# A change to a kernel

A Trainium2 kernel in raw Bass. Each change is traced through the code before it is run; then its result is given, and at the end why.

## The inputs

From the reference program:

~~~python
D_MODEL = 1024
BATCH = 1
SEQ = 128
DEPTH = 2
DEC_BATCH = 1
DEC_SEQ = 128
PAST_LEN = 128
GRID_W = 64
N_EVEN = (DEPTH + 1) // 2
N_ODD = DEPTH // 2
N_HEADS_A = D_MODEL // 256
HEAD_DIM_A = 64
VAL_DIM_A = 2 * HEAD_DIM_A
MIX_A = N_HEADS_A * VAL_DIM_A
QK_W = N_HEADS_A * 2 * HEAD_DIM_A
SG_GROUPS = 4
SG_CHUNK = 128
SG_DIM = (D_MODEL - MIX_A) // SG_GROUPS
MIX_B = SG_GROUPS * SG_DIM
IN_W = 2 * QK_W + MIX_A + 2 * MIX_B
POOL_WINDOWS = (2, 4, 8, 16)
POOL_DIM = D_MODEL // len(POOL_WINDOWS)
N_EXPERTS = 16
N_EXPERT_GROUPS = 4
EXPERTS_PER_GROUP = N_EXPERTS // N_EXPERT_GROUPS
TOP_K = 2
D_FF_EXPERT = D_MODEL // 2
ROPE_BASE = 10000.0
Q_BLOCK = 128
N_MOD = 6
EPS = 1e-6
kernel_name = 'hybrid_diffusion_prefix_trunk_step'
~~~

The reference program's inputs, by name, type and shape:

~~~text
x_prompt: float32 [1, 128, 1024]
x_sample: float32 [1, 128, 1024]
cache_k: float32 [1, 1, 128, 4, 2, 64]
cache_v: float32 [1, 1, 128, 4, 128]
c: float32 [1, 1024]
c_ctx: float32 [1024]
norm1_g: float32 [2, 1024]
norm2_g: float32 [2, 1024]
w_ada: float32 [2, 1024, 6144]
b_ada: float32 [2, 6144]
w_in: float32 [1, 1024, 2560]
w_out: float32 [1, 1024, 1024]
q_norm_g: float32 [1, 64]
k_norm_g: float32 [1, 64]
lam_q1: float32 [1, 64]
lam_k1: float32 [1, 64]
lam_q2: float32 [1, 64]
lam_k2: float32 [1, 64]
subln_g: float32 [1, 128]
sg_w: float32 [1, 4, 128, 128]
sg_b: float32 [1, 4, 128]
pool_w: float32 [1, 4, 256, 256]
pool_scale: float32 [1, 1024]
router_w: float32 [1024, 16]
router_b: float32 [16]
w_gate: float32 [2, 16, 1024, 512]
w_up: float32 [2, 16, 1024, 512]
w_down: float32 [2, 16, 512, 1024]
~~~

## The kernel

This version passes the check below. Parts that the changes do not touch are left out, as marked.

~~~python
from contextlib import ExitStack
import math
import numpy as np
import concourse.bass as bass
from concourse import mybir
F32 = mybir.dt.float32
I32 = mybir.dt.int32
BF16 = mybir.dt.bfloat16
ALU = mybir.AluOpType
ACT = mybir.ActivationFunctionType
AX_X = mybir.AxisListType.X
P = 128
D = 1024
KD = D // P
NS = 2
H, DH = 4, 64
NE = 16
FF = 512
KF = FF // P
CAP = 64
NTILE = NS * P // CAP
SLOT = 4096
NSLOT = 9
LAM0 = 0.8 - 0.6 * math.exp(0.0)
EPS = 1e-6
NPART = 3
BIG = 1.0e30
GRID_W = 64
WINDOWS = (2, 4, 8, 16)
SH1, SC1, G1, SH2, SC2, G2 = range(6)
C_ID, C_UP, C_ONE, C_POOL = 0, 128, 256, 384
C_SEL = C_POOL + 4 * P
C_CMP = C_SEL + 2 * P
C_IOTA = C_CMP + NE
C_RANK = C_IOTA + NTILE * CAP
C_COS = C_RANK + 20
C_SIN = C_COS + 64
C_PART = C_SIN + 64
C_N = C_PART + NPART - 1
# ... lines 40 to 66 left out
NPAIR = NE // 2
PAIR_UNITS = 6
def ring_plan():
    filled, last = [0] * NSLOT, [None] * NSLOT
# ... lines 71 to 78 left out
        for kind, u, slot in plan:
# ... lines 80 to 83 left out
        last = [None] * NSLOT
# ... lines 85 to 87 left out
def trunk_kernel(nc, x_prompt, x_sample, cache_k, cache_v, c, c_ctx, norm1_g, norm2_g, w_ada, b_ada,
# ... lines 89 to 92 left out
    with ExitStack() as ctx:
        def sb(name, shape, dt=F32):
            return ctx.enter_context(nc.sbuf_tensor(name, shape, dt))
        def sem(name):
            return ctx.enter_context(nc.semaphore(name))
        ring = sb("ring", [P, NSLOT * SLOT])
        x = sb("x", [P, NS, D])
        h = sb("h", [P, NS, D])
        hT = sb("hT", [P, KD, NS * P])
        modp = sb("modp", [P, 3, 512], BF16)
        sel_b = sb("sel_b", [P, NS * P], BF16)
        tab = sb("tab", [P, C_N])
        gam = sb("gam", [P, D])
        bada = sb("bada", [32, 512])
        condT = sb("condT", [P, KD, 32])
        cond = sb("cond", [P, NS, KD])
        rwp = sb("rwp", [P, KD, 32])
        zero_b = sb("zero_b", [P, 512], BF16)
        rb = sb("rb", [P, NE])
        work = sb("work", [P, 3840])
        st = sb("st", [P, 9 * 8])
        rt = sb("rt", [P, 11 * 32 + 48])
        posm = sb("posm", [P, NS, NE + 2])
        gt = sb("gt", [P, NS, NE + 2])
        cnt = sb("cnt", [1, NPAIR], I32)
        vecs = sb("vecs", [P, 2 * 64 + P + 4 + 4])
        bank = [ctx.enter_context(nc.psum_tensor(f"bank{i}", [P, 512], F32)) for i in range(8)]
        def col(a, n):
            return tab[:, a:a + n]
        ident, upper, ones = col(C_ID, P), col(C_UP, P), col(C_ONE, P)
        def slot(i, n=SLOT):
            return ring[:, i * SLOT:i * SLOT + n]
        at = [4 * SLOT]
        def take(n):
            at[0] += n
            assert at[0] <= 7 * SLOT
            return ring[:, at[0] - n:at[0]]
        qk = take(2048).rearrange("p (s t n) -> p s t n", s=NS, t=2)
        vv = take(1024).rearrange("p (s n) -> p s n", s=NS)
# ... lines 132 to 144 left out
        tmp = work[:, 2048:2560]
        xs = work[:, 0:1024]
        xg = work[:, 1024:2048].rearrange("p (k s) -> p k s", k=KD)
        act = work[:, 2048:2560]
        actT = work[:, 2560:3072].rearrange("p (k s) -> p k s", k=KF)
        ysb = work[:, 2048:3072].rearrange("p (q n) -> p q n", q=2)
        STg = work[:, 3072:3328].rearrange("p (s t) -> p s t", s=NS)
        S = work[:, 3328:3584].rearrange("p (s c) -> p s c", s=NS)
        Sg = work[:, 3584:3840].rearrange("p (s c) -> p s c", s=NS)
        gate = work[:, 1024:2048].rearrange("p (q n) -> p q n", q=2)
        rest = work[:, 2048:2560]
        lgT = work[:, 3072:3328]
        rw = work[:, 3072:3200].rearrange("p (k e) -> p k e", k=KD)
        pscale = work[:, 0:1024]
        sq_junk = work[:, 2560:3584]
        hTf = hT[:, :, :].rearrange("p k t -> p (k t)")
        o_xg = hTf[:, 0:1024].rearrange("p (k s) -> p k s", k=KD)
        o_S = hTf[:, 1024:1280].rearrange("p (s c) -> p s c", s=NS)
        o_Sg = hTf[:, 1280:1536].rearrange("p (s c) -> p s c", s=NS)
        lams = work[:, 2560:2816]
        qg, kg, subg = vecs[:, 0:64], vecs[:, 64:128], vecs[:, 128:256]
        lamv, sgbT = vecs[:, 256:260], vecs[:, 260:264]
        ssq = st[:, 0:8]
        qss = st[:, 8:16]
        oss = st[:, 16:24]
        mx = st[:, 24:40].rearrange("p (s c h) -> p s c h", s=NS, c=2)
        esum = st[:, 40:56].rearrange("p (s c h) -> p s c h", s=NS, c=2)
        w_landed = [sem(f"w_landed{i}") for i in range(NSLOT)]
        first_in, attn_in, gam_in, ps_in = sem("first_in"), sem("attn_in"), sem("gam_in"), sem("ps_in")
# ... lines 174 to 188 left out
        res_ready, gate_sb, res_used, x_ready = sem("res_ready"), sem("gate_sb"), sem("res_used"), sem("x_ready")
        lgT_psum, lgT_sb = sem("lgT_psum"), sem("lgT_sb")
        logit_psum, router_exp, chosen, pos_psum, routed = (sem("logit_psum"), sem("router_exp"),
                                                            sem("chosen"), sem("pos_psum"), sem("routed"))
# ... lines 193 to 199 left out
        ovf_pe, ovf_act, ovf_dve = sem("ovf_pe"), sem("ovf_act"), sem("ovf_dve")
# ... lines 201 to 203 left out
        def expert_weights(w, l, e, n):
            flat = w.rearrange("l e (p k) f -> (l e) p (k f)", k=n)
            return flat[bass.ds(NE * l + e, 1), :, :].rearrange("a p n -> p (a n)")
# ... lines 207 to 211 left out
        def _(eng):
            def wait_used(name):
                kind, u = name
                if kind == "ada":
                    eng.wait_ge(ada_done, u // 4 + 1)
                elif kind == "win":
                    eng.wait_ge(win_psum, 2 * u + 2)
                elif kind == "wout":
                    eng.wait_ge(res_ready, u + 3)
                else:
                    eng.wait_ge(pool_done, 1)
            def unit(name):
# ... lines 224 to 227 left out
                if kind == "pool":
                    dst = slot(i, 2048).rearrange("p (m n) -> p m n", m=8)
                    eng.dma_start(dst, pool_v).then_inc(w_landed[i], 16)
                    return
                src = {"ada": lambda: ada_v[u // 12, :, :, 512 * (u % 12):512 * (u % 12) + 512],
                       "win": lambda: win_v[:, :, 512 * u:512 * u + 512],
                       "wout": lambda: wout_v[:, :, 512 * u:512 * u + 512]}[kind]()
                eng.dma_start(slot(i).rearrange("p (k n) -> p k n", k=KD), src).then_inc(w_landed[i], 16)
            def wait_expert_unit(l, n, it):
                done = (gate_done, up_done, down_done)[n % PAIR_UNITS // 2]
                eng.wait_ge(done, 3 * it + (NPAIR * l + n // PAIR_UNITS + 1))
            def load_pair(l, p, it):
                start, _, last_unit = LAYER[l]
                for j in range(PAIR_UNITS):
                    n = PAIR_UNITS * p + j
                    i = (start + n) % NSLOT
                    if n >= NSLOT:
                        wait_expert_unit(l, n - NSLOT, it)
                    elif last_unit[i]:
                        wait_used(last_unit[i])
# ... lines 248 to 251 left out
                    w, k = ((w_gate, KD), (w_up, KD), (w_down, KF))[j // 2]
                    eng.dma_start(slot(i), expert_weights(w, l, 6 * it + (2 * p + j % 2), k)).then_inc(w_landed[i], 16)
            for dst, src in ((cond[:, 0, :], c_ctx.rearrange("(p k) -> p k", k=KD)),
                             (cond[:, 1, :], c[0].rearrange("(p k) -> p k", k=KD)),
                             (bada[0:24, :], b_ada.rearrange("l (u n) -> (l u) n", n=512)),
                             (bada[24:32, :], b_ada[0].rearrange("(u n) -> u n", n=512)[0:8, :])):
                eng.dma_start(dst, src).then_inc(first_in, 16)
            eng.dma_start(tab[:, :], table[:, :]).then_inc(tab_in, 16)
            for name in first_units:
# ... lines 261 to 264 left out
            for l in range(2):
                load_pair(l, 0, 0)
                load_pair(l, 1, 0)
                with eng.Fori(0, 2) as it:
                    for p in range(2, 5):
                        load_pair(l, p, it)
                if l == 0:
                    for n, name in enumerate(second_units):
                        if n < NSLOT:
                            wait_expert_unit(0, NPAIR * PAIR_UNITS - NSLOT + n, 0)
                        unit(name)
            for s, y in enumerate((y_prompt, y_sample)):
                eng.wait_ge(x_ready, 7 + s)
                eng.dma_start(y[0], x[:, s, :]).then_inc(y_out, 16)
            eng.wait_ge(y_out, 32)
        @block.gpsimd
        def _(eng):
            eng.wait_ge(qk_ready, 3)
            eng.dma_start(state_k[0, 0].rearrange("t h c d -> t (h c d)"), qk[:, 0, 1, :]).then_inc(state_out, 16)
            eng.wait_ge(win_evac, 5)
            eng.dma_start(state_v[0, 0].rearrange("t h d -> t (h d)"), vv[:, 0, :]).then_inc(state_out, 16)
            eng.wait_ge(state_out, 32)
        def mod_unit(j, hf):
            return 2 * j + hf
        @block.tensor
        def _(eng):
            mm = nc.tensor.matmul
            def ada_batch(b, chunks=range(KD)):
                if b >= 2:
                    eng.wait_ge(mod_ready, b - 1)
                ws = []
                for g in range(4):
                    i, fill, _ = UNIT["ada", 4 * b + g]
                    eng.wait_ge(w_landed[i], 16 * fill)
                    ws.append(slot(i).rearrange("p (k n) -> p k n", k=KD))
                out = bank[6 + b % 2]
                for k in chunks:
                    for g in range(4):
                        mm(out[32 * g:32 * g + 32, :], condT[:, k, :], ws[g][:, k, :],
                           start=k == 0, stop=False, skip_group_check=True)
                if KD - 1 not in chunks:
                    return
                for g in range(4):
                    a = 4 * b + g
                    last = mm(out[32 * g:32 * g + 2 * NPART, :],
                              ident[0:32, a:a + 1].broadcast_to([32, 2 * NPART]), bada[:, :],
                              start=False, stop=True, skip_group_check=True)
                last.then_inc(ada_done, 1)
            def broadcast_mod(out, l, j, hf, s):
                u = mod_unit(j, hf)
                g = u % 4
                eng.wait_ge(mod_ready, 3 * l + u // 4 + 1)
                return mm(out, sel_b[32 * g:32 * g + 32, s * P:(s + 1) * P],
                          modp[32 * g:32 * g + 32, u // 4 % 3, :], start=True, stop=True)
            def norm_scales(n):
                for cc in range(4):
                    if cc >= 2:
                        eng.wait_ge(sc_used, 4 * n + cc - 1)
                    broadcast_mod(bank[6 + cc % 2][:, :], n // 2, 3 * (n % 2) + 1, cc % 2,
                                  cc // 2).then_inc(sc_ready, 1)
            def norm_shifts(n):
                for cc in range(4):
                    broadcast_mod(bank[cc][:, :], n // 2, 3 * (n % 2), cc % 2, cc // 2).then_inc(sh_ready, 1)
            def transpose_rows(cidx, wait_source):
                for ii in range(4 * cidx, 4 * cidx + 4):
                    s, j = (ii % 4) // 2, ii % 2
                    wait_source(s)
                    if ii >= 2:
                        eng.wait_ge(tr_done, ii - 1)
                    for kk in range(4):
                        last = nc.tensor.transpose(bank[4 + j][:, kk * P:(kk + 1) * P],
                                                   h[:, s, 4 * j + kk::KD], ident)
                    last.then_inc(tr_psum, 1)
            def residual_gates(r, l, j):
                for ri in range(4 * r, 4 * r + 4):
                    if ri % 4 >= 2:
                        eng.wait_ge(gate_sb, ri - 1)
                    broadcast_mod(bank[4 + ri % 2][:, :], l, j, ri % 2, (ri % 4) // 2).then_inc(res_ready, 1)
            def route(l):
# ... lines 344 to 364 left out
                mm(bank[6][:, 96:112], ones, m0, start=True, stop=False)
                mm(bank[6][:, 96:112], ones, m1, start=False, stop=True).then_inc(pos_psum, 1)
            def gather(src, q):
                for s in range(NS):
                    last = mm(bank[6 + q][:, :], src[:, s, :], h[:, s, 512 * q:512 * q + 512],
                              start=s == 0, stop=s == NS - 1)
                return last
            def gathered_transposes():
                for k in range(KD):
                    last = nc.tensor.transpose(bank[4 + k // 4][:, (k % 4) * P:(k % 4 + 1) * P], xs[:, k::KD], ident)
                return last
            def side_by_side(out, lhs, wa, wb, nk):
                for k in range(nk):
                    for q, w in enumerate((wa, wb)):
                        last = mm(out[CAP * q:CAP * (q + 1), :], lhs[:, k, CAP * q:CAP * (q + 1)], w(k),
                                  start=k == 0, stop=k == nk - 1, skip_group_check=True)
                return last
            def project(out, lhs, slots):
                v = [slot(i).rearrange("p (k f) -> p k f", k=KD) for i in slots]
                return side_by_side(out, lhs, lambda k: v[0][:, k, :], lambda k: v[1][:, k, :], KD)
            def down(slots, q):
                v = [slot(i).rearrange("p (k d) -> p k d", k=KF) for i in slots]
                cs = slice(512 * q, 512 * q + 512)
                return side_by_side(bank[6 + q], actT, lambda k: v[0][:, k, cs], lambda k: v[1][:, k, cs], KF)
            def activation_transposes():
                for k in range(KF):
                    last = nc.tensor.transpose(bank[4][:, k * P:(k + 1) * P], act[:, k::KF], ident)
                return last
            def scatter_transposes(sg):
                for s in range(NS):
                    last = nc.tensor.transpose(bank[5][:, s * P:(s + 1) * P], sg[:, s, :], ident)
                return last
            def scatter():
                for s in range(NS):
                    for q in range(2):
                        last = mm(bank[2 * s + q][:, :], STg[:, s, :], ysb[:, q, :], start=False, stop=False,
                                  skip_group_check=True)
                return last
            def pair(l, p, it=None):
                start, filled, _ = LAYER[l]
                ln = NPAIR * l
                t = 0 if it is None else 3 * it
                first = it is None and p == 0
                slots, landed = [], []
                for j in range(PAIR_UNITS):
                    n = PAIR_UNITS * p + j
                    i = (start + n) % NSLOT
                    slots.append(i)
                    fills = filled[i] + 1 + sum((start + m) % NSLOT == i for m in range(n))
                    landed.append(16 * fills if it is None else 32 * it + 16 * fills)
                def wait_unit(*js):
                    for j in js:
                        eng.wait_ge(w_landed[slots[j]], landed[j])
                def tile(q):
                    base = 18 * (ln + p) + 6 * q + (0 if it is None else 54 * it)
                    eng.wait_ge(ovf_dve, base + 1)
                    gather(o_S, 0)
                    gather(o_S, 1).then_inc(ovf_pe, 1)
                    eng.wait_ge(ovf_dve, base + 2)
                    gathered_transposes().then_inc(ovf_pe, 1)
                    eng.wait_ge(ovf_dve, base + 3)
                    project(bank[4], o_xg, slots[0:2])
                    project(bank[5], o_xg, slots[2:4]).then_inc(ovf_pe, 1)
                    eng.wait_ge(ovf_dve, base + 4)
                    activation_transposes()
                    scatter_transposes(o_Sg).then_inc(ovf_pe, 1)
                    eng.wait_ge(ovf_dve, base + 5)
                    down(slots[4:6], 0)
                    down(slots[4:6], 1).then_inc(ovf_pe, 1)
                    eng.wait_ge(ovf_dve, base + 6)
                    scatter().then_inc(ovf_pe, 1)
                n = eng.value_load(cnt[0:1, bass.ds(t + p, 1)], min_val=0, max_val=NS * P)
                eng.wait_ge(xg_act, t + (9 * l + p + 1))
                eng.wait_ge(xg_dve, t + (9 * l + p + 1))
                with eng.If(n > CAP):
                    wait_unit(*range(PAIR_UNITS))
                    tile(0)
                    with eng.If(n > 2 * CAP):
                        tile(1)
                        tile(2)
                    with eng.Else():
                        eng.wait_ge(ovf_pe, 18 * (ln + p) + 6 + (0 if it is None else 54 * it))
                        eng.sem_inc(ovf_pe, 12)
                    eng.nop()
                with eng.Else():
                    eng.sem_inc(ovf_pe, 18)
                wait_unit(0, 1)
                project(bank[4], xg, slots[0:2]).then_inc(gate_done, 1)
                wait_unit(2, 3)
                project(bank[5], xg, slots[2:4]).then_inc(up_done, 1)
                eng.wait_ge(S_ready, t + (9 * l + p + 2))
                gather(S, 0).then_inc(gat_done, 1)
                eng.wait_ge(Sg_ready, t + (ln + p + 1))
                eng.wait_ge(act_ready, t + (ln + p + 1))
                activation_transposes().then_inc(actT_psum, 1)
                scatter_transposes(Sg).then_inc(actT_psum, 1)
                gather(S, 1).then_inc(gat_done, 1)
                wait_unit(4, 5)
                eng.wait_ge(actT_ready, t + (ln + p + 1))
                eng.wait_ge(xs_ready, 2 * t + (2 * (9 * l + p + 2) - 1))
                down(slots[4:6], 0).then_inc(down_half, 1)
                eng.wait_ge(xs_ready, 2 * t + 2 * (9 * l + p + 2))
                down(slots[4:6], 1).then_inc(down_done, 1)
                eng.wait_ge(ST_ready, t + (ln + p + 1))
                gathered_transposes().then_inc(xgT_psum, 1)
                eng.wait_ge(y_act, t + (ln + p + 1))
                eng.wait_ge(y_dve, t + (ln + p + 1))
                scatter().then_inc(scat_done, 1)
            def moe(l):
                eng.wait_ge(routed, l + 1)
                eng.wait_ge(S_ready, 9 * l + 1)
                gather(S, 0).then_inc(gat_done, 1)
                gather(S, 1).then_inc(gat_done, 1)
                eng.wait_ge(xs_ready, 2 * (9 * l + 1))
                gathered_transposes().then_inc(xgT_psum, 1)
                pair(l, 0)
                pair(l, 1)
# ... lines 482 to 525 left out
            def score(b, s, cmap, heads):
                keys, n = (kTp, P) if s == 0 else (kTs, 2 * P)
                r = slice(64 * cmap, 64 * cmap + 64)
                for q, hh in enumerate(heads):
                    last = mm(bank[b][:, q * n:(q + 1) * n], qT[r, s, hh, :], keys[r, hh, :], start=True, stop=True)
                return last
# ... lines 532 to 619 left out
        def _(eng):
            eng.dma_start(gam[:, :], norm1_g[0:1, :].broadcast_to([P, D])).then_inc(gam_in, 16)
            for dst, src in ((ck, cache_k[0, 0].rearrange("t h c d -> t (h c d)")),
                             (cv, cache_v[0, 0].rearrange("t h d -> t (h d)")),
# ... lines 624 to 633 left out
                             (rw[:, :, :], router_w.rearrange("(p k) e -> p k e", k=KD))):
                eng.dma_start(dst, src).then_inc(attn_in, 16)
            def evac(dst, b, cols=slice(0, 512)):
                return eng.activation(dst, b[:, cols], ACT.Copy)
            def evac_mod(b):
                eng.wait_ge(ada_done, b + 1)
                evac(modp[:, b % 3, :], bank[6 + b % 2]).then_inc(mod_first, 1)
            def squares(n):
                for s in range(NS):
                    if n:
                        eng.wait_ge(x_ready, 2 * (n - 1) + s + 1)
                    eng.activation(hTf[:, s * D:(s + 1) * D], x[:, s, :], ACT.Square,
                                   accum_out=ssq[:, 2 * n + s:2 * n + s + 1]).then_inc(ss_ready, 1)
            def evac_gates(r):
                for ri in range(4 * r, 4 * r + 4):
                    eng.wait_ge(res_ready, ri + 1)
                    if ri % 4 >= 2:
                        eng.wait_ge(res_used, ri - 1)
                    evac(gate[:, ri % 2, :], bank[4 + ri % 2]).then_inc(gate_sb, 1)
            def evac_transposes(cidx):
                for ii in range(4 * cidx, 4 * cidx + 4):
                    s, j = (ii % 4) // 2, ii % 2
                    eng.wait_ge(tr_psum, ii + 1)
                    eng.activation(hT[:, 4 * j:4 * j + 4, s * P:(s + 1) * P],
                                   bank[4 + j][:, :].rearrange("p (k t) -> p k t", k=4),
                                   ACT.Copy).then_inc(tr_done, 1)
            def pair(l, p, it=None):
                ln = NPAIR * l
                t = 0 if it is None else 3 * it
                n = eng.value_load(cnt[0:1, bass.ds(t + p, 1)], min_val=0, max_val=NS * P)
                def tile(q):
                    eng.wait_ge(ovf_pe, 18 * (ln + p) + 6 * q + 3 + (0 if it is None else 54 * it))
                    eng.activation(act, bank[4][:, :], ACT.Silu).then_inc(ovf_act, 1)
                with eng.If(n > CAP):
                    tile(0)
                    with eng.If(n > 2 * CAP):
                        tile(1)
                        tile(2)
                    with eng.Else():
                        eng.wait_ge(ovf_act, 3 * (ln + p) + 1 + (0 if it is None else 9 * it))
                        eng.sem_inc(ovf_act, 2)
                    eng.nop()
                with eng.Else():
                    eng.sem_inc(ovf_act, 3)
                eng.wait_ge(gate_done, t + (ln + p + 1))
                eng.activation(act, bank[4][:, :], ACT.Silu).then_inc(silu_done, 1)
                for q in range(2):
                    eng.wait_ge(gat_done, 2 * t + (2 * (9 * l + p + 1) + q + 1))
                    evac(xs[:, 512 * q:512 * q + 512], bank[6 + q]).then_inc(xs_ready, 1)
                eng.wait_ge(down_half, t + (ln + p + 1))
                evac(ysb[:, 0, :], bank[6]).then_inc(y_act, 1)
                eng.wait_ge(xgT_psum, t + (9 * l + p + 2))
                evac(work[:, 1024:1536], bank[4]).then_inc(xg_act, 1)
            def moe(l):
                eng.wait_ge(logit_psum, l + 1)
                eng.activation(rt[:, 0:32], bank[6][:, 0:32], ACT.Exp, scale=-1.0).then_inc(router_exp, 1)
                for q in range(2):
                    eng.wait_ge(gat_done, 2 * 9 * l + q + 1)
                    evac(xs[:, 512 * q:512 * q + 512], bank[6 + q]).then_inc(xs_ready, 1)
                eng.wait_ge(xgT_psum, 9 * l + 1)
                evac(work[:, 1024:1536], bank[4]).then_inc(xg_act, 1)
                eng.wait_ge(routed, l + 1)
                pair(l, 0)
                pair(l, 1)
                with eng.Fori(0, 2) as it:
                    for p in range(2, 5):
                        pair(l, p, it)
            def load_gamma(v, used):
                eng.wait_ge(gam_used, used)
                eng.dma_start(gam[:, :], v.broadcast_to([P, D])).then_inc(gam_in, 16)
            eng.wait_ge(first_in, 16 * 4)
            eng.wait_ge(zeroed, 1)
            for i in range(NPART):
                eng.activation(condT[:, :, NS * i:NS * (i + 1)].rearrange("p k s -> p s k"), cond[:, :, :],
                               ACT.Silu).then_inc(cond_ready, 1)
            eng.wait_ge(x_in, 32)
            squares(0)
# ... lines 711 to 713 left out
            for i in range(10):
                u, s = i // 2, i % 2
                eng.wait_ge(win_psum, i + 1)
                dst = (qk[:, s, 0, :], qk[:, s, 1, :], vv[:, s, :], gu[:, s, :], gv[:, s, :])[u]
                eng.activation(dst, bank[i % 2][:, :], ACT.Copy if u < 3 else ACT.Gelu_apprx_tanh).then_inc(win_evac, 1)
            load_gamma(norm2_g[0:1, :], 1)
            for i in (2, 3):
                eng.wait_ge(qkT_psum, i + 1)
                dst = qT[:, 1, :, :] if i == 2 else kTs[:, :, P:2 * P]
                eng.activation(dst, bank[2 + i][:, :].rearrange("p (h t) -> p h t", h=H), ACT.Copy).then_inc(qkT_act, 1)
            eng.wait_ge(lam_dots, 1)
            eng.activation(lamv[:, 2:4], lamv[:, 0:2], ACT.Exp).then_inc(lam_exp, 1)
# ... lines 726 to 734 left out
            for i, dst in enumerate((work[:, 0:512], work[:, 1024:1536], work[:, 1536:2048])):
                eng.wait_ge(aT_psum, i + 1)
                evac(dst, bank[i]).then_inc(aT_sb, 1)
            for s in range(NS):
                eng.wait_ge(o_psum, s + 1)
# ... lines 740 to 750 left out
            moe(0)
            eng.wait_ge(scat_done, NPAIR)
            eng.dma_start(pscale, pool_scale[0:1, :].broadcast_to([P, D])).then_inc(ps_in, 16)
            eng.wait_ge(xg_dve, 9)
            evac_gates(1)
            squares(2)
            evac_mod(3)
            for ii in range(4):
                s, j = ii // 2, ii % 2
                eng.wait_ge(dT_psum, ii + 1)
                eng.activation(hT[:, 4 * j:4 * j + 4, s * P:(s + 1) * P],
                               bank[4 + j][:, :].rearrange("p (k t) -> p k t", k=4), ACT.Copy).then_inc(dT_sb, 1)
            load_gamma(norm2_g[1:2, :], 3)
            evac_mod(4)
# ... lines 765 to 772 left out
        def _(eng):
            steps = [0]
            def chain(ins):
                steps[0] += 1
                ins.then_inc(dve_step, 1)
                eng.wait_ge(dve_step, steps[0])
            def rstd(v, n):
                w = v.shape[1]
                y, t = st[:, 56:56 + w], st[:, 64:64 + w]
                chain(eng.tensor_scalar(v, v, 1.0 / n, EPS, ALU.mult, ALU.add))
                chain(eng.tensor_scalar(t.bitcast(I32), v.bitcast(I32), 1, None, ALU.logical_shift_right))
                chain(eng.tensor_scalar(y.bitcast(I32), t.bitcast(I32), -1.0, float(0x5f3759df), ALU.mult, ALU.add))
                for i in range(3):
                    chain(eng.tensor_tensor(t, y, y, ALU.mult))
                    chain(eng.scalar_tensor_tensor(t, t, -0.5, v, ALU.mult, ALU.mult))
                    chain(eng.scalar_tensor_tensor(v if i == 2 else y, t, 1.5, y, ALU.add, ALU.mult))
            def split(b):
                eng.wait_ge(mod_first, b + 1)
                v, part = bank[6 + b % 2][:, :], modp[:, b % 3, :]
                chain(eng.scalar_tensor_tensor(rest, part, col(C_PART, 1), v, ALU.mult, ALU.add))
                chain(eng.tensor_copy(part, rest))
                eng.scalar_tensor_tensor(part, part, col(C_PART + 1, 1), rest, ALU.mult,
                                         ALU.add).then_inc(mod_ready, 1)
                eng.wait_ge(mod_ready, b + 1)
# ... lines 797 to 840 left out
            def r2(a, n=16):
                return rt[:, a:a + 2 * n].rearrange("p (s e) -> p s e", s=NS)
            def bcast(ap, shape):
                return ap.broadcast_to(shape)
            def first_of(out, v, m, w, rank, n):
                shape = [P, NS, n]
                chain(eng.tensor_reduce(m, v, axis=AX_X, op=ALU.max))
                chain(eng.tensor_tensor(w, v, m.unsqueeze(2).broadcast_to(shape), ALU.is_equal))
                chain(eng.tensor_tensor(w, w, rank.unsqueeze(1).broadcast_to(shape), ALU.mult))
                chain(eng.tensor_reduce(m, w, axis=AX_X, op=ALU.max))
                chain(eng.tensor_tensor(out, w, m.unsqueeze(2).broadcast_to(shape), ALU.is_equal))
            def route(l):
# ... lines 853 to 864 left out
                for s in range(NS):
# ... lines 866 to 869 left out
                    chain(eng.tensor_tensor(ps[:, :, 5:6], vs[:, :, 1:2], vs[:, :, 2:3], ALU.add))
                chain(eng.tensor_reduce(gs, pair, axis=AX_X, op=ALU.max))
                first_of(g1h, gs, m, w4, col(C_RANK + 16, 4), 4)
                chain(eng.tensor_copy(ing.rearrange("p s (g e) -> p s g e", g=4),
                                      g1h.unsqueeze(3).broadcast_to([P, NS, 4, 4])))
                chain(eng.tensor_tensor(sel, sel, ing, ALU.mult))
                chain(eng.tensor_scalar(ing, ing, 1.0, BIG, ALU.subtract, ALU.mult))
                chain(eng.tensor_tensor(sel, sel, ing, ALU.add))
                first_of(one1, sel, m, w16, col(C_RANK, 16), 16)
                chain(eng.scalar_tensor_tensor(sel, one1, -4.0 * BIG, sel, ALU.mult, ALU.add))
                first_of(one2, sel, m, w16, col(C_RANK, 16), 16)
                eng.tensor_tensor(mask, one1, one2, ALU.add).then_inc(chosen, 1)
                eng.wait_ge(chosen, l + 1)
                chain(eng.tensor_tensor(w16, mask, sc, ALU.mult))
                chain(eng.tensor_reduce(m, w16, axis=AX_X, op=ALU.add))
                chain(eng.reciprocal(m, m))
                chain(eng.tensor_tensor(gt[:, :, 0:NE], w16, m.unsqueeze(2).broadcast_to([P, NS, NE]), ALU.mult))
                eng.wait_ge(pos_psum, l + 1)
                pp = bank[6][:, 64:96].rearrange("p (s e) -> p s e", s=NS)
                chain(eng.scalar_tensor_tensor(w16, pp, 1.0, mask, ALU.add, ALU.mult))
                chain(eng.tensor_scalar(posm[:, :, 0:NE], w16, 1.0, None, ALU.subtract))
                eng.tensor_reduce(cnt[:, :], bank[6][0:1, 96:112].rearrange("p (a b) -> p a b", b=2), axis=AX_X,
                                  op=ALU.max).then_inc(routed, 1)
                eng.wait_ge(routed, l + 1)
            def one_hot(dst, e, q):
                shape = [P, NS, 2, CAP]
                return eng.tensor_tensor(dst.rearrange("p s (e c) -> p s e c", e=2),
                                         posm[:, :, bass.ds(e, 2)].unsqueeze(3).broadcast_to(shape),
                                         col(C_IOTA + q * CAP, CAP).unsqueeze(1).unsqueeze(1).broadcast_to(shape),
                                         ALU.is_equal)
            def pair(l, p, it=None):
                ln = NPAIR * l
                t = 0 if it is None else 3 * it
                e = 2 * p if it is None else 6 * it + 2 * p
                n = eng.value_load(cnt[0:1, bass.ds(t + p, 1)], min_val=0, max_val=NS * P)
                def tile(q):
                    base = 18 * (ln + p) + 6 * q + (0 if it is None else 54 * it)
                    one_hot(o_S, e, q + 1)
                    one_hot(o_Sg, e, q + 1)
                    eng.drain()
                    v = o_Sg.rearrange("p s (e c) -> p s e c", e=2)
                    eng.tensor_tensor(v, v, gt[:, :, bass.ds(e, 2)].unsqueeze(3).broadcast_to([P, NS, 2, CAP]),
                                      ALU.mult).then_inc(ovf_dve, 1)
                    eng.wait_ge(ovf_pe, base + 1)
                    eng.tensor_copy(xs[:, 0:512], bank[6][:, :])
                    eng.tensor_copy(xs[:, 512:1024], bank[7][:, :]).then_inc(ovf_dve, 1)
                    eng.wait_ge(ovf_pe, base + 2)
                    eng.tensor_copy(hTf[:, 0:512], bank[4][:, :])
                    eng.tensor_copy(hTf[:, 512:1024], bank[5][:, :]).then_inc(ovf_dve, 1)
                    eng.wait_ge(ovf_act, 3 * (ln + p) + q + 1 + (0 if it is None else 9 * it))
                    eng.tensor_tensor(act, act, bank[5][:, :], ALU.mult).then_inc(ovf_dve, 1)
                    eng.wait_ge(ovf_pe, base + 4)
                    eng.tensor_copy(work[:, 2560:3072], bank[4][:, :])
                    eng.tensor_copy(work[:, 3072:3328], bank[5][:, 0:256]).then_inc(ovf_dve, 1)
                    eng.wait_ge(ovf_pe, base + 5)
                    eng.tensor_copy(ysb[:, 0, :], bank[6][:, :])
                    eng.tensor_copy(ysb[:, 1, :], bank[7][:, :]).then_inc(ovf_dve, 1)
                with eng.If(n > CAP):
                    tile(0)
                    with eng.If(n > 2 * CAP):
                        tile(1)
                        tile(2)
                    with eng.Else():
                        eng.wait_ge(ovf_dve, 18 * (ln + p) + 6 + (0 if it is None else 54 * it))
                        eng.sem_inc(ovf_dve, 12)
                    eng.nop()
                with eng.Else():
                    eng.sem_inc(ovf_dve, 18)
                eng.wait_ge(gat_done, 2 * t + 2 * (9 * l + p + 1))
                one_hot(S, e + 2, 0).then_inc(S_ready, 1)
                one_hot(Sg, e, 0).then_inc(Sg_half, 1)
                eng.wait_ge(Sg_half, t + (ln + p + 1))
                v = Sg.rearrange("p s (e c) -> p s e c", e=2)
                eng.tensor_tensor(v, v, gt[:, :, bass.ds(e, 2)].unsqueeze(3).broadcast_to([P, NS, 2, CAP]),
                                  ALU.mult).then_inc(Sg_ready, 1)
                eng.wait_ge(silu_done, t + (ln + p + 1))
                eng.wait_ge(up_done, t + (ln + p + 1))
                eng.tensor_tensor(act, act, bank[5][:, :], ALU.mult).then_inc(act_ready, 1)
                eng.wait_ge(actT_psum, 2 * t + (2 * (ln + p) + 1))
                eng.tensor_copy(work[:, 2560:3072], bank[4][:, :]).then_inc(actT_ready, 1)
                eng.wait_ge(actT_psum, 2 * t + (2 * (ln + p) + 2))
                eng.tensor_copy(work[:, 3072:3328], bank[5][:, 0:256]).then_inc(ST_ready, 1)
                eng.wait_ge(down_done, t + (ln + p + 1))
                eng.tensor_copy(ysb[:, 1, :], bank[7][:, :]).then_inc(y_dve, 1)
                eng.wait_ge(xgT_psum, t + (9 * l + p + 2))
                eng.tensor_copy(work[:, 1536:2048], bank[5][:, :]).then_inc(xg_dve, 1)
            def moe(l):
                route(l)
                one_hot(S, 0, 0).then_inc(S_ready, 1)
                eng.wait_ge(xgT_psum, 9 * l + 1)
                eng.tensor_copy(work[:, 1536:2048], bank[5][:, :]).then_inc(xg_dve, 1)
                pair(l, 0)
                pair(l, 1)
                with eng.Fori(0, 2) as it:
                    for p in range(2, 5):
                        pair(l, p, it)
# ... lines 966 to 970 left out
            eng.wait_ge(tab_in, 16)
            eng.tensor_copy(sel_b[:, :], col(C_SEL, NS * P)).then_inc(sel_ready, 1)
            eng.wait_ge(cond_ready, NPART)
            norm(0, ())
            eng.wait_ge(attn_in, 16 * 13)
            eng.tensor_copy(rwp[:, :, 0:NE], rw[:, :, :]).then_inc(rw_ready, 1)
            chain(eng.tensor_tensor(lams[:, 0:128], lams[:, 0:128], lams[:, 128:256], ALU.mult))
            eng.tensor_reduce(lamv[:, 0:2], lams[:, 0:128].rearrange("p (a n) -> p a n", a=2), axis=AX_X,
# ... lines 979 to 1013 left out
            for i, dst in enumerate((qT[:, 0, :, :], kTp)):
                eng.wait_ge(qkT_psum, i + 1)
                eng.tensor_copy(dst, bank[2 + i][:, :].rearrange("p (h t) -> p h t", h=H)).then_inc(qkT_dve, 1)
            for g, (s, b0, heads) in enumerate(((0, 0, 4), (1, 2, 2), (1, 4, 2))):
                eng.wait_ge(score_psum, g + 1)
# ... lines 1019 to 1057 left out
_INS = ['x_prompt', 'x_sample', 'cache_k', 'cache_v', 'c', 'c_ctx', 'norm1_g', 'norm2_g', 'w_ada', 'b_ada',
        'w_in', 'w_out', 'q_norm_g', 'k_norm_g', 'lam_q1', 'lam_k1', 'lam_q2', 'lam_k2', 'subln_g',
        'sg_w', 'sg_b', 'pool_w', 'pool_scale', 'router_w', 'router_b', 'w_gate', 'w_up', 'w_down']
_OUTS = [(1, P, D), (1, P, D), (1, 1, P, H, 2, DH), (1, 1, P, H, 2 * DH)]
def kernel(**inputs):
# ... lines 1063 to 1068 left out
    for name in _INS:
# ... lines 1070 to 1072 left out
        args.append(nc.dram_tensor(f"in_{name}_dram", a.shape, _mybir.dt.from_np(a.dtype), kind="ExternalInput").ap())
    t = constant_table()
    arrays["in_table_dram"] = t
    args.append(nc.dram_tensor("in_table_dram", t.shape, _mybir.dt.float32, kind="ExternalInput").ap())
    for i, shape in enumerate(_OUTS):
        args.append(nc.dram_tensor(f"out_{i}_dram", shape, _mybir.dt.float32, kind="ExternalOutput").ap())
# ... lines 1079 to 1082 left out
~~~

## The check

Each version is built for the chip and then run in the instruction-level simulator with its race detector on. The run must end, and the outputs must be finite and agree with the reference within bounds. A version can fail by a data race, a semaphore race, a deadlock, NaN or inf, wrong values, a read of memory that it has not written, or a refusal by the build. The simulator fills memory that was never written with NaN and refuses most reads of bytes that still belong to an earlier tile.

## Change 1, to the kernel above

~~~diff
--- before.py
+++ after.py
@@ -114,7 +114,7 @@
         rt = sb("rt", [P, 11 * 32 + 48])
         posm = sb("posm", [P, NS, NE + 2])
         gt = sb("gt", [P, NS, NE + 2])
-        cnt = sb("cnt", [1, NPAIR], I32)
+        cnt = sb("cnt", [1, NE + NPAIR], I32)
         vecs = sb("vecs", [P, 2 * 64 + P + 4 + 4])
         bank = [ctx.enter_context(nc.psum_tensor(f"bank{i}", [P, 512], F32)) for i in range(8)]
         def col(a, n):
@@ -158,7 +158,8 @@
         pscale = work[:, 0:1024]
         sq_junk = work[:, 2560:3584]
         hTf = hT[:, :, :].rearrange("p k t -> p (k t)")
-        o_xg = hTf[:, 0:1024].rearrange("p (k s) -> p k s", k=KD)
+        o_xg = hTf[:, 0:512].rearrange("p (k s) -> p k s", k=4)
+        o_up = hTf[0:CAP, 512:1024]
         o_S = hTf[:, 1024:1280].rearrange("p (s c) -> p s c", s=NS)
         o_Sg = hTf[:, 1280:1536].rearrange("p (s c) -> p s c", s=NS)
         lams = work[:, 2560:2816]
@@ -284,6 +285,34 @@
             eng.wait_ge(win_evac, 5)
             eng.dma_start(state_v[0, 0].rearrange("t h d -> t (h d)"), vv[:, 0, :]).then_inc(state_out, 16)
             eng.wait_ge(state_out, 32)
+        def overflow(eng, own, per_tile, l, p, it, tile):
+            t = 0 if it is None else 3 * it
+            e0 = 2 * p if it is None else 6 * it + 2 * p
+            per_expert = 3 * per_tile
+            base = 2 * per_expert * (NPAIR * l + p)
+            def so_far(n):
+                return base + n if it is None else 6 * per_expert * it + (base + n)
+            n = eng.value_load(cnt[0:1, bass.ds(t + (NE + p), 1)], min_val=0, max_val=NS * P)
+            with eng.If(n > CAP):
+                for j in range(2):
+                    if j:
+                        eng.wait_ge(own, so_far(per_expert))
+                        eng.nop()
+                    ne = eng.value_load(cnt[0:1, bass.ds(e0 + j, 1)], min_val=0, max_val=NS * P)
+                    with eng.If(ne > CAP):
+                        tile(j, 0)
+                        with eng.If(ne > 2 * CAP):
+                            tile(j, 1)
+                            tile(j, 2)
+                        with eng.Else():
+                            eng.wait_ge(own, so_far(per_expert * j + per_tile))
+                            eng.sem_inc(own, 2 * per_tile)
+                        eng.nop()
+                    with eng.Else():
+                        eng.sem_inc(own, per_expert)
+                    eng.nop()
+            with eng.Else():
+                eng.sem_inc(own, 2 * per_expert)
         def mod_unit(j, hf):
             return 2 * j + hf
         @block.tensor
@@ -415,39 +444,49 @@
                 def wait_unit(*js):
                     for j in js:
                         eng.wait_ge(w_landed[slots[j]], landed[j])
-                def tile(q):
-                    base = 18 * (ln + p) + 6 * q + (0 if it is None else 54 * it)
+                def tile(j, q):
+                    base = 36 * (ln + p) + 18 * j + 6 * q + (0 if it is None else 108 * it)
+                    wg, wu = [slot(slots[i + j]).rearrange("p (k f) -> p k f", k=KD) for i in (0, 2)]
+                    wd = slot(slots[4 + j]).rearrange("p (k d) -> p k d", k=KF)
                     eng.wait_ge(ovf_dve, base + 1)
-                    gather(o_S, 0)
-                    gather(o_S, 1).then_inc(ovf_pe, 1)
+                    for q2 in range(2):
+                        for s in range(NS):
+                            last = mm(bank[6][CAP * q2:CAP * (q2 + 1), :], o_S[:, s, CAP * q2:CAP * (q2 + 1)],
+                                      h[:, s, :].rearrange("p (m k) -> p k m", k=KD)[:, 4 * q2:4 * q2 + 4, :],
+                                      start=s == 0, stop=s == NS - 1, skip_group_check=True)
+                    last.then_inc(ovf_pe, 1)
                     eng.wait_ge(ovf_dve, base + 2)
-                    gathered_transposes().then_inc(ovf_pe, 1)
+                    for k in range(4):
+                        last = nc.tensor.transpose(bank[4][:, k * P:(k + 1) * P], xs[:, k * P:(k + 1) * P], ident)
+                    last.then_inc(ovf_pe, 1)
                     eng.wait_ge(ovf_dve, base + 3)
-                    project(bank[4], o_xg, slots[0:2])
-                    project(bank[5], o_xg, slots[2:4]).then_inc(ovf_pe, 1)
+                    for k in range(KD):
+                        lhs = o_xg[:, k % 4, CAP * (k // 4):CAP * (k // 4 + 1)]
+                        for q2, w in enumerate((wg, wu)):
+                            last = mm(bank[4][CAP * q2:CAP * (q2 + 1), :], lhs, w[:, k, :],
+                                      start=k == 0, stop=k == KD - 1, skip_group_check=True)
+                    last.then_inc(ovf_pe, 1)
                     eng.wait_ge(ovf_dve, base + 4)
                     activation_transposes()
                     scatter_transposes(o_Sg).then_inc(ovf_pe, 1)
                     eng.wait_ge(ovf_dve, base + 5)
-                    down(slots[4:6], 0)
-                    down(slots[4:6], 1).then_inc(ovf_pe, 1)
+                    for k in range(KF):
+                        for q2 in range(2):
+                            last = mm(bank[6][CAP * q2:CAP * (q2 + 1), :], actT[:, k, 0:CAP],
+                                      wd[:, k, 512 * q2:512 * q2 + 512],
+                                      start=k == 0, stop=k == KF - 1, skip_group_check=True)
+                    last.then_inc(ovf_pe, 1)
                     eng.wait_ge(ovf_dve, base + 6)
-                    scatter().then_inc(ovf_pe, 1)
-                n = eng.value_load(cnt[0:1, bass.ds(t + p, 1)], min_val=0, max_val=NS * P)
+                    for q2 in range(2):
+                        rows = slice(CAP * q2, CAP * (q2 + 1))
+                        for s in range(NS):
+                            last = mm(bank[2 * s + q2][:, :], STg[rows, s, :], ysb[rows, 0, :],
+                                      start=False, stop=False, skip_group_check=True)
+                    last.then_inc(ovf_pe, 1)
                 eng.wait_ge(xg_act, t + (9 * l + p + 1))
                 eng.wait_ge(xg_dve, t + (9 * l + p + 1))
-                with eng.If(n > CAP):
-                    wait_unit(*range(PAIR_UNITS))
-                    tile(0)
-                    with eng.If(n > 2 * CAP):
-                        tile(1)
-                        tile(2)
-                    with eng.Else():
-                        eng.wait_ge(ovf_pe, 18 * (ln + p) + 6 + (0 if it is None else 54 * it))
-                        eng.sem_inc(ovf_pe, 12)
-                    eng.nop()
-                with eng.Else():
-                    eng.sem_inc(ovf_pe, 18)
+                eng.nop()
+                overflow(eng, ovf_pe, 6, l, p, it, tile)
                 wait_unit(0, 1)
                 project(bank[4], xg, slots[0:2]).then_inc(gate_done, 1)
                 wait_unit(2, 3)
@@ -660,21 +699,11 @@
             def pair(l, p, it=None):
                 ln = NPAIR * l
                 t = 0 if it is None else 3 * it
-                n = eng.value_load(cnt[0:1, bass.ds(t + p, 1)], min_val=0, max_val=NS * P)
-                def tile(q):
-                    eng.wait_ge(ovf_pe, 18 * (ln + p) + 6 * q + 3 + (0 if it is None else 54 * it))
-                    eng.activation(act, bank[4][:, :], ACT.Silu).then_inc(ovf_act, 1)
-                with eng.If(n > CAP):
-                    tile(0)
-                    with eng.If(n > 2 * CAP):
-                        tile(1)
-                        tile(2)
-                    with eng.Else():
-                        eng.wait_ge(ovf_act, 3 * (ln + p) + 1 + (0 if it is None else 9 * it))
-                        eng.sem_inc(ovf_act, 2)
-                    eng.nop()
-                with eng.Else():
-                    eng.sem_inc(ovf_act, 3)
+                def tile(j, q):
+                    eng.wait_ge(ovf_pe, 36 * (ln + p) + 18 * j + 6 * q + 3 + (0 if it is None else 108 * it))
+                    eng.activation(act, bank[4][:, :], ACT.Silu)
+                    eng.activation(o_up, bank[4][CAP:2 * CAP, :], ACT.Copy).then_inc(ovf_act, 1)
+                overflow(eng, ovf_act, 1, l, p, it, tile)
                 eng.wait_ge(gate_done, t + (ln + p + 1))
                 eng.activation(act, bank[4][:, :], ACT.Silu).then_inc(silu_done, 1)
                 for q in range(2):
@@ -888,8 +917,9 @@
                 pp = bank[6][:, 64:96].rearrange("p (s e) -> p s e", s=NS)
                 chain(eng.scalar_tensor_tensor(w16, pp, 1.0, mask, ALU.add, ALU.mult))
                 chain(eng.tensor_scalar(posm[:, :, 0:NE], w16, 1.0, None, ALU.subtract))
-                eng.tensor_reduce(cnt[:, :], bank[6][0:1, 96:112].rearrange("p (a b) -> p a b", b=2), axis=AX_X,
-                                  op=ALU.max).then_inc(routed, 1)
+                eng.tensor_copy(cnt[:, 0:NE], bank[6][0:1, 96:112])
+                eng.tensor_reduce(cnt[:, NE:NE + NPAIR], bank[6][0:1, 96:112].rearrange("p (a b) -> p a b", b=2),
+                                  axis=AX_X, op=ALU.max).then_inc(routed, 1)
                 eng.wait_ge(routed, l + 1)
             def one_hot(dst, e, q):
                 shape = [P, NS, 2, CAP]
@@ -901,40 +931,30 @@
                 ln = NPAIR * l
                 t = 0 if it is None else 3 * it
                 e = 2 * p if it is None else 6 * it + 2 * p
-                n = eng.value_load(cnt[0:1, bass.ds(t + p, 1)], min_val=0, max_val=NS * P)
-                def tile(q):
-                    base = 18 * (ln + p) + 6 * q + (0 if it is None else 54 * it)
-                    one_hot(o_S, e, q + 1)
-                    one_hot(o_Sg, e, q + 1)
+                def tile(j, q):
+                    base = 36 * (ln + p) + 18 * j + 6 * q + (0 if it is None else 108 * it)
+                    shape = [P, NS, 2, CAP]
+                    for dst in (o_S, o_Sg):
+                        eng.tensor_tensor(dst.rearrange("p s (e c) -> p s e c", e=2),
+                                          posm[:, :, bass.ds(e + j, 1)].unsqueeze(3).broadcast_to(shape),
+                                          col(C_IOTA + (q + 1) * CAP, CAP).unsqueeze(1).unsqueeze(1).broadcast_to(shape),
+                                          ALU.is_equal)
                     eng.drain()
                     v = o_Sg.rearrange("p s (e c) -> p s e c", e=2)
-                    eng.tensor_tensor(v, v, gt[:, :, bass.ds(e, 2)].unsqueeze(3).broadcast_to([P, NS, 2, CAP]),
+                    eng.tensor_tensor(v, v, gt[:, :, bass.ds(e + j, 1)].unsqueeze(3).broadcast_to(shape),
                                       ALU.mult).then_inc(ovf_dve, 1)
                     eng.wait_ge(ovf_pe, base + 1)
-                    eng.tensor_copy(xs[:, 0:512], bank[6][:, :])
-                    eng.tensor_copy(xs[:, 512:1024], bank[7][:, :]).then_inc(ovf_dve, 1)
+                    eng.tensor_copy(xs[:, 0:512], bank[6][:, :]).then_inc(ovf_dve, 1)
                     eng.wait_ge(ovf_pe, base + 2)
-                    eng.tensor_copy(hTf[:, 0:512], bank[4][:, :])
-                    eng.tensor_copy(hTf[:, 512:1024], bank[5][:, :]).then_inc(ovf_dve, 1)
-                    eng.wait_ge(ovf_act, 3 * (ln + p) + q + 1 + (0 if it is None else 9 * it))
-                    eng.tensor_tensor(act, act, bank[5][:, :], ALU.mult).then_inc(ovf_dve, 1)
+                    eng.tensor_copy(hTf[:, 0:512], bank[4][:, :]).then_inc(ovf_dve, 1)
+                    eng.wait_ge(ovf_act, 6 * (ln + p) + 3 * j + q + 1 + (0 if it is None else 18 * it))
+                    eng.tensor_tensor(act[0:CAP, :], act[0:CAP, :], o_up, ALU.mult).then_inc(ovf_dve, 1)
                     eng.wait_ge(ovf_pe, base + 4)
                     eng.tensor_copy(work[:, 2560:3072], bank[4][:, :])
                     eng.tensor_copy(work[:, 3072:3328], bank[5][:, 0:256]).then_inc(ovf_dve, 1)
                     eng.wait_ge(ovf_pe, base + 5)
-                    eng.tensor_copy(ysb[:, 0, :], bank[6][:, :])
-                    eng.tensor_copy(ysb[:, 1, :], bank[7][:, :]).then_inc(ovf_dve, 1)
-                with eng.If(n > CAP):
-                    tile(0)
-                    with eng.If(n > 2 * CAP):
-                        tile(1)
-                        tile(2)
-                    with eng.Else():
-                        eng.wait_ge(ovf_dve, 18 * (ln + p) + 6 + (0 if it is None else 54 * it))
-                        eng.sem_inc(ovf_dve, 12)
-                    eng.nop()
-                with eng.Else():
-                    eng.sem_inc(ovf_dve, 18)
+                    eng.tensor_copy(ysb[:, 0, :], bank[6][:, :]).then_inc(ovf_dve, 1)
+                overflow(eng, ovf_dve, 6, l, p, it, tile)
                 eng.wait_ge(gat_done, 2 * t + 2 * (9 * l + p + 1))
                 one_hot(S, e + 2, 0).then_inc(S_ready, 1)
                 one_hot(Sg, e, 0).then_inc(Sg_half, 1)
~~~

### Trace

1. The diff, hunk by hunk.
 - `cnt` grows from 8 to 24 int32.
 - `o_xg` shrinks to `hTf[:, 0:512]`, and the new `o_up` is `hTf[0:64, 512:1024]`.
 - A shared helper `overflow` is added. It loads `cnt[NE+p+t]` and `cnt[e0+j]`, nests the If blocks and tops up the engine's own semaphore.
 - PE: `tile(j, q)` handles one expert, with banks 6, 4, 5 and 0 to 3. The inline If is removed and a `nop` added.
 - ACT: `tile(j, q)` does Silu and then a copy into `o_up`. The inline If is removed.
 - `route`: a copy into `cnt[0:16]`, then the reduce into `cnt[16:24]`.
 - DVE: `tile(j, q)` handles one expert. The inline If is removed.

2. Are the `cnt` indices and writers right? The copy fills 0..15 and the reduce fills 16..23. Only the reduce increments `routed`, but both run on VectorE, whose queue is FIFO, with the copy first. Pair index `t + NE + p` runs from 16 to 3+16+4 = 23. Expert index `e0 + j` reaches 6+8+1 = 15. All 24 words are written before `routed`, and PE and ACT wait on `routed` before their pairs. The growth is 64 bytes.

3. Do the semaphore counts agree? For PE and DVE, `per_tile` is 6, `per_expert` 18 and a pair 36. `so_far` adds 6·18 = 108 per loop trip, and the tiles use `36 * (ln + p) + 18 * j + 6 * q` plus `108 * it`. For ACT a pair is 6 and a trip 18, and the DVE wait is `6 * (ln + p) + 3 * j + q + 1` plus `18 * it`.
 - First pair (l=0, p=0): j=0 covers 1..18 and j=1 covers 19..36.
 - Middle (l=0, p=3, it=1): base 108+108 = 216, which is six pairs before it.
 - Last (l=1, p=4, it=1): base 36·12+108 = 540, end 576 = 16 pairs of 36.
 All three agree.

4. Can a skipped expert top up too early? With one tile taken, Else waits for `so_far(per_expert * j + per_tile)` and then adds 12, giving 18. With j=0 skipped, `sem_inc(own, 18)` is followed by the wait on `so_far(18)` before j=1. With the pair skipped, 36 is added. The engines branch on the same words, so their paths match and no cycle appears: DVE 1, PE 1, DVE 2, PE 2, DVE 3, PE 3, ACT, DVE 4, PE 4, DVE 5, PE 5, DVE 6, PE 6.

5. Is the gather layout right? Columns of `h` are m·8+k, and the view `"p (m k) -> p k m"` sliced `4*q2:4*q2+4` gives 4×128 = 512 columns, one bank. Rows 0..63 of bank 6 hold k=0..3 and rows 64..127 hold k=4..7. DVE copies it to `xs[:, 0:512]`, four transposes fill bank 4, and DVE copies that to `hTf[:, 0:512]`. Then `o_xg[:, k % 4, CAP * (k // 4):...]` picks, for k=5, block 1 and slots 64..127, which is chunk 5. That is right.

6. Are the accumulation groups in shared banks safe? Groups q2=0 and 1 write partitions 0..63 and 64..127, so their quadrants differ. The Trainium skill's PSUM page gives the zero region as bank × quadrants written, so neither start clears the other's bits.

7. Are gate, up and `o_up` consistent? Bank 4 rows 0..63 are gate and rows 64..127 up. ACT applies Silu to all rows, then copies rows 64..127 into `o_up` on partitions 0..63 and increments `ovf_act`. DVE multiplies `act[0:64]` by `o_up`; both start in quadrant 0. Rows 64..127 of `act` hold finite Silu(up) and are transposed, but `actT[:, k, 0:CAP]` drops them. `o_up` is rewritten only after the next tile's PE step 3, which follows DVE's multiply through `ovf_dve`. This is ordered.

8. Does the scatter use two row tiles in one bank? `rows` 0..63 go with q2=0 to banks 0 and 2, and rows 64..127 with q2=1 to banks 1 and 3. No bank is shared between row tiles in one scatter. `o_Sg` holds the same expert in both column halves, so `STg` rows 64..127 repeat the slots, and `ysb[rows, 0, :]` carries the matching half of the output columns. The values are right.

9. Which waits left with the removed PE block? The old If began with `wait_unit(*range(PAIR_UNITS))`, which ran `eng.wait_ge(w_landed[slots[j]], landed[j])` for all six weight units before `tile(0)`. The new PE sequence is: wait `xg_act`, wait `xg_dve`, `eng.nop()`, `overflow(eng, ovf_pe, 6, l, p, it, tile)`, and only then `wait_unit(0, 1)`. Does `overflow` or the new `tile` wait on `w_landed`? `overflow` waits only on `own`. `tile` waits only on `ovf_dve` base+1 to base+6. It then reads `wg` and `wu` from `slots[j]` and `slots[2+j]`, and `wd` from `slots[4+j]`.

10. Does anything else order those reads after the DMA? The sync queue issues `eng.dma_start(slot(i), expert_weights(...)).then_inc(w_landed[i], 16)`. DVE and ACT tile code waits on no `w_landed`, so `ovf_dve` carries nothing about the weights. Earlier PE waits concern earlier fills: pair p uses units 6p..6p+5, each a new fill with a larger `landed`. For p=2, it=0, units 12..17 land in slots (start+3) to (start+8) mod 9, reusing units 3..8; the DMA waits for those to be consumed, while PE has only waited for their previous contents. Even for p=0, `wait_unit` first runs after `overflow`. The Trainium skill's DMA page says that only the full completion increment shows the data landed, and PE has not waited for it. The read of `w[:, k, :]` and the DMA write of the same slot are therefore unordered.

11. Is the branch taken? It needs an expert with more than CAP = 64 of the 256 tokens. There are 512 assignments over 16 experts, a mean of 32, but each token takes both experts from a single chosen group, so loads are uneven; two layers give 32 counts. The printed lines do not fix the counts. One overflow is enough. Were none to occur, the tiles would not run and the remaining path is ordered as before.

12. Weighing. Indices, counts, layouts and bank use close. What remains is the missing `w_landed` wait ahead of every overflow tile, a read-write race between a weight DMA and the PE matmul. If it came through undetected, the result could be wrong values from stale slot contents, but the race is met first. The forecast is a data race, with the residual chance that no expert overflows.

Verdict before the run: it fails with a data race (chance of passing: 21 in 100).

### Result

The version failed with a data race.

~~~text
RaceCondition: Single-core race (core 0)
READ(ring) without proper synchronization with prior op WRITE(ring) that updates w_landed2 to 64, but this READ only waited on w_landed2 >= 48. The prior op is SDMA packets on HWDGE queue of SP (qSPDynamicHW) engines 0,1,2,3,4,5,6,7,8,9,10,11,12,13,14,15 (#33 on engine 0).
Prior Instruction I-106 :  SP DMACopy wait:S[res_ready]>=3 out=[dt.float32@ring_set+8192:[[36864, 128], [1, 4096]]] in=[dt.float32@in_w_gate_dram_set+1572864:[[4096, 128], [1, 4096]]] queue=qSPDynamicHW mode=Copy oob_is_err=True cce_op=AluOpType.bypass single_packet=False ant_dge_precooked=True  update:S[w_landed2]+=16
Current Instruction I-1519 :  PE Matmult wait:S[ovf_dve]>=57 out=[dt.float32@bank4_set:[[512, 64], [1, 512]]] in=[dt.float32@ring_set+8192:[[36864, 128], [1, 512]], dt.float32@hT_set:[[2048, 128], [1, 64]]] start_tensor_calc=True stop_tensor_calc=False tile_size=(128, 64) tile_position=(0, 0) 
~~~

## Trying a fix

Steps 9 and 10 found this. `I-1519` waits on `ovf_dve` >= 57, which is 36 + 18 + 3: pair 1, `tile(1, 0)`, layer 0. It reads slot 2 having waited only for `w_landed2` >= 48, while `I-106`, the load of expert 3's gate weights, brings it to 64.

~~~diff
--- before.py
+++ after.py
@@ -449,4 +449,6 @@
                     wg, wu = [slot(slots[i + j]).rearrange("p (k f) -> p k f", k=KD) for i in (0, 2)]
                     wd = slot(slots[4 + j]).rearrange("p (k d) -> p k d", k=KF)
+                    if q == 0:
+                        wait_unit(j, 2 + j, 4 + j)
                     eng.wait_ge(ovf_dve, base + 1)
                     for q2 in range(2):
~~~

`tile(j, 0)` always precedes `tile(j, 1)` and `tile(j, 2)`, so one wait on the expert's gate, up and down units covers every read of `wg`, `wu` and `wd`. The loads of pair p need only units of earlier pairs consumed, so no deadlock arises. No count changes. The risk is a second fault in the nested branches, or in the row-tiled scatter, that this race hid; the ordering recounted there holds, so passing is likelier. Chance of passing: 82 in 100.

The patched version passed the check.

The run confirms that the race on the ring is gone and that no second fault showed; the patched version was not run on a chip. The patch cures the fault, as the waits sit inside the taken branch and cover just the three units a tile reads. The forecast's "need only units of earlier pairs consumed" is too narrow: for `n < NSLOT` the load calls `wait_used(last_unit[i])` where `last_unit[i]` is set, as the message's `res_ready` wait shows.

## Why change 1 failed

The rule comes from the message and the Trainium skill's page "DMA: Bandwidth & Descriptors": an engine may read what a DMA wrote once the full completion increment has been waited for, by that engine or by one whose later signal it waits for; here PE had waited only for `w_landed2` >= 48, not 64. Before the change, `wait_unit(*range(PAIR_UNITS))` ahead of `tile(0)` protected these reads.

A chip could be harmed too: without that wait the matmul may read stale weights (not run).

The trace in hindsight. The forecast of a data race was right. Step 9 decided it, by listing the wait that left with the removed block; step 10 closed the other routes, and both hold. Step 11 left open whether any expert overflows, since the counts are not printed; the message settles it, because a tile of layer 0, pair 1, j=1 ran. Pair 0 and expert 2 likely took the skip branches, as the first report is for expert 3. The patched version's pass bears out that the missing wait was the fault that the check met.

To carry over. When an overflow branch is rewritten into a shared helper, list every wait in the removed block and find, for each operand the new branch reads that a DMA fills, the wait on its DMA semaphore that is ordered before the read, on that engine or on one whose later signal that engine waits for.
